# A change to a kernel

A Trainium2 kernel in raw Bass. Each change is traced through the code before it is run; then its result is given, and at the end why.

## The inputs

From the reference program:

~~~python
D_MODEL = 1024
BATCH = 1
SEQ = 512
DEPTH = 1
ROPE_THETA = 500000.0
EPS = 1e-6
Q_BLOCK = 128
NEG = -1e30
MLA_HEADS = 8
MLA_NOPE = 64
MLA_ROPE = 32
MLA_QK = MLA_NOPE + MLA_ROPE
MLA_V = 64
MLA_Q_LORA = 768
MLA_KV_LORA = 256
NSA_HEADS = 8
NSA_KV_GROUPS = 2
NSA_REP = NSA_HEADS // NSA_KV_GROUPS
NSA_HEAD = 64
NSA_ROT = NSA_HEAD // 4
CMP_LEN = 32
CMP_STRIDE = 16
CMP_HIDDEN = 256
SEL_LEN = 64
SEL_TOP = 8
SEL_Q_BLOCK = 64
WINDOW = 256
N_NSA_BRANCH = 3
FORCE_BONUS = 1e4
KV_W = NSA_KV_GROUPS * NSA_HEAD
N_BRANCH = 2
D_FF = -(-8 * D_MODEL // (3 * 256)) * 256
N_MOD = 6
IN_SIZES = (MLA_Q_LORA, MLA_KV_LORA, MLA_ROPE, NSA_HEADS * NSA_HEAD,
            KV_W, KV_W, KV_W, KV_W, KV_W, KV_W,
            NSA_HEADS * N_NSA_BRANCH, D_MODEL, D_MODEL)
D_IN = sum(IN_SIZES)
DEPTH_2 = 2
HEAD_DIM = 64
N_HEADS = D_MODEL // HEAD_DIM
N_HEADS_A = N_HEADS // 4
N_HEADS_B = N_HEADS // 4
N_HEADS_C = N_HEADS - N_HEADS_A - N_HEADS_B
WIDTH_A = N_HEADS_A * HEAD_DIM
def setup_inputs(seed=0):
    out = dict(first_inputs(seed))
    for name, value in second_inputs(seed + 1).items():
        if name != "x":
            out[name + "_2"] = value
    return out
def setup_inputs(seed=0):
    import zlib
    import numpy as np
    out = dict(_drawn_inputs(seed))
    spreads = {}
    factors = {'norm1_gain': 8.0,
     'mla_q_a_gain': 8.0,
     'mla_kv_a_gain': 8.0,
     'mla_q_gain': 8.0,
     'mla_k_gain': 8.0,
     'nsa_q_gain': 8.0,
     'nsa_kc_gain': 8.0,
     'nsa_ks_gain': 8.0,
     'nsa_kw_gain': 8.0,
     'cmp_pos_k': 8.0,
     'cmp_w1_k': 3.048,
     'cmp_w2_k': 3.172,
     'cmp_pos_v': 4.097,
     'norm2_gain': 7.092,
     'g_mix_2': 2.992,
     'lambda_k1_2': 4.108,
     'lambda_q2_2': 2.84,
     'g_diff_2': 42.848,
     'g_ffn_2': 7.945,
     'conv_b_2': 15.498,
     'g_final_2': 22.924}
    for name, (base, spread) in spreads.items():
        noise = np.random.default_rng([zlib.crc32(name.encode()), seed]).standard_normal(out[name].shape)
        drawn = base * np.exp(spread * noise) if base else spread * noise
        out[name] = __import__('jax').numpy.asarray(drawn.astype(out[name].dtype))
    for name, factor in factors.items():
        out[name] = (out[name] * factor).astype(out[name].dtype)
    return out
~~~

## The kernel

This version passes the check below. Parts that the changes do not touch are left out, as marked.

~~~python
import math
from contextlib import ExitStack
import numpy as np
import concourse.bass as bass
from concourse import mybir
D_MODEL, SEQ = 1024, 512
P = 128
KD = D_MODEL // P
TT = SEQ // P
LAYERS = 2
MLA_HEADS, MLA_NOPE, MLA_ROPE, MLA_V = 8, 64, 32, 64
MLA_QK = MLA_NOPE + MLA_ROPE
Q_LORA, KV_LORA = 768, 256
HEADS, GROUPS, HD = 8, 2, 64
REP = HEADS // GROUPS
ROT = HD // 4
CMP_LEN, CMP_STRIDE, CMP_HIDDEN = 32, 16, 256
N_CMP = (SEQ - CMP_LEN) // CMP_STRIDE + 1
# ... lines 19 to 24 left out
NEG = 1e30
N_MOD = 6
TAIL = 312
# ... lines 28 to 30 left out
DIFF = 32
# ... lines 32 to 38 left out
for _name, _n in (("norm1", KD), ("norm2", KD), ("q_a", Q_LORA // P), ("kv_a", KV_LORA // P),
                  ("mix", LAYERS * KD), ("ffn", LAYERS * KD), ("final", KD), ("ada_b", N_ADA),
                  ("conv_w", LAYERS * 3 * 2 * FB), ("conv_b", LAYERS * 2 * FB)):
    COLS[_name] = sum(n for _, n in COLS.values()), _n
NCOL = sum(n for _, n in COLS.values())
ROWS = {}
for _name, _n in (("mla_q", MLA_QK), ("mla_k", MLA_QK), ("q", HD), ("kc", HD), ("ks", HD), ("kw", HD),
                  ("diff", LAYERS * HD), ("lq1", LAYERS * DIFF), ("lk1", LAYERS * DIFF),
                  ("lq2", LAYERS * DIFF), ("lk2", LAYERS * DIFF)):
    ROWS[_name] = sum(n for _, n in ROWS.values()), _n
NROW = sum(n for _, n in ROWS.values())
# ... lines 50 to 56 stand in the diff
    a = 6.28125
    b = float(np.float32(round((2 * math.pi - a) * 2 ** 20) / 2 ** 20))
    c = float(np.float32(2 * math.pi - a - b))
    return a, b, c
def build(nc, xT_d, slabs_d, ada_d, c_d, cols_d, rows_d, consts_d, strips_d, pos_d, cpos_d,
# ... lines 62 to 66 left out
    with ctx:
        def sb(name, shape, dt=f32):
            return ctx.enter_context(nc.sbuf_tensor(name, shape, dt))
        def sem(name):
            return ctx.enter_context(nc.semaphore(name))
        xT = sb("xT", [P, KD, SEQ])
        raw = sb("raw", [P, 2, SLAB])
        w_hi = sb("w_hi", [P, 2, SLAB], f32r)
        w_lo = sb("w_lo", [P, 2, SLAB], f32r)
        aux = sb("aux", [P, 2, D_MODEL])
        cols = sb("cols", [P, NCOL])
        rows = sb("rows", [P, NROW])
        consts = sb("consts", [P, NCONST])
        strip2 = sb("strip2", [P, SEQ])
        mod = sb("mod", [P, N_ADA])
        trig = sb("trig", [P, 2, TT, N_FREQ])
        ctrig = sb("ctrig", [P, 2, ROT // 2])
        posi = sb("posi", [P, 2 * TT + 1], i32)
        stats = sb("stats", [P, 256])
        small = sb("small", [P, 64])
        zero_c = sb("zero_c", [P, 2])
        negmax = sb("negmax", [P, 8])
        rowsum = sb("rowsum", [P, 4, TT])
        arena_at = -(-nc.sbuf_base // 32) * 32
        arena_size = 122880
        sb("arena", [P, arena_size // 4])
        def at(name, offset, shape, dt=f32):
            n = 4 * int(np.prod(shape[1:]))
            assert offset + n <= arena_size, (name, offset + n)
            return nc.alloc_sbuf_tensor_at(name, shape, dt, offset=arena_at + offset)
        z_tail = at("z_tail", 0, [P, TT, TAIL])
        z = at("z", 4992, [P, 4, TT, 512])
        h_hi = at("h_hi", 37760, [P, KD, SEQ], f32r)
        h_lo = at("h_lo", 54144, [P, KD, SEQ], f32r)
        cmpw = at("cmpw", 70528, [P, 2, CMP_CHUNKS, CMP_HIDDEN])
# ... lines 102 to 108 stand in the diff
        n_rope = at("n_rope", 37760, [P, 4, HEADS * TT * ROT // 2])
        n_sq2 = at("n_sq2", 66432, [P, 2, TT * GROUPS * HD])
        l_sq = at("l_sq", 41856, [P, 512])
        c_sq = at("c_sq", 58240, [P, GROUPS * HD])
        c_rope = at("c_rope", 59264, [P, 4, GROUPS * ROT // 2])
        c_stage = at("c_stage", 50048, [P, TT, 4, 2, HD])
        c_kT = at("c_kT", 58240, [P, 4, SEQ])
        flat = at("flat", 107392, [P, 2, CMP_CHUNKS, GROUPS, N_CMP])
        c_sm = at("c_sm", 50048, [P, REP, TT, 32])
        c_p = at("c_p", 62336, [P, GROUPS, REP * TT, 32])
        c_pT = at("c_pT", 54144, [P, REP * TT, P])
        otmp_n = at("otmp_n", 68480, [P, TT, HD])
        O_nsa = at("O_nsa", 103296, [P, TT, HEADS * HD])
        cmpw2 = sb("cmpw2", [P, 2, 2, HD])
        cmpp = sb("cmpp", [P, 2, CMP_CHUNKS])
# ... lines 124 to 130 stand in the diff
        kv_m = at("kv_m", 37760, [P, TT, MLA_HEADS * (MLA_NOPE + MLA_V)])
        m_sq = at("m_sq", 54144, [P, TT * MLA_HEADS * MLA_QK])
        mk_sq = at("mk_sq", 86912, [P, TT * MLA_HEADS * MLA_QK])
# ... lines 134 to 137 left out
        qT_m = at("qT_m", 70528, [P, MLA_HEADS, SEQ])
        kT_m = at("kT_m", 86912, [P, MLA_HEADS, SEQ])
# ... lines 140 to 155 left out
        a_lo = at("a_lo", 77824, [P, FB, SEQ], f32r)
        tg, tv = aux[:, 0, 0:SEQ], aux[:, 0, SEQ:2 * SEQ]
        ta, tsg = aux[:, 1, 0:SEQ], aux[:, 1, SEQ:2 * SEQ]
# ... lines 159 to 164 stand in the diff
        otmp_2 = at("otmp_2", 120832, [P, TT, HD])
        sq_2 = at("sq_2", 116736, [P, TT * 4 * HD])
        o_hi = at("o_hi", 0, [P, KD, SEQ], f32r)
        o_lo = at("o_lo", 16384, [P, KD, SEQ], f32r)
        PS = ctx.enter_context(nc.psum_tensor("PS", [P, 8, 512], f32))
        def const(name):
            a, n = CONSTS[name]
            return consts[:, a:a + n]
        def col(name, i=0, n=1):
            a = COLS[name][0]
            return cols[:, a + i:a + i + n]
        def row(name, i=0, n=None):
            a, m = ROWS[name]
# ... lines 178 to 183 stand in the diff
        rest_loaded = sem("rest_loaded")
        ada_first_loaded = [sem(f"ada_first_loaded{q}") for q in range(4)]
        cmpw_loaded = sem("cmpw_loaded")
# ... lines 187 to 207 left out
        turned = sem("turned")
        turned_act, turned_dve = sem("turned_act"), sem("turned_dve")
# ... lines 210 to 215 left out
        def _(sp):
# ... lines 217 to 219 left out
            def load_slab(slot, n):
                src = slabs_d[n] if isinstance(n, int) else slabs_d[ds(n, 1)].rearrange("o p f -> (o p) f")
                sp.dma_start(raw[:, slot, :], src).then_inc(slab_loaded[slot], 16)
            def load_ada(slot, n):
                src = ada_d[n] if isinstance(n, int) else ada_d[ds(n, 1)].rearrange("o p f -> (o p) f")
                sp.dma_start(aux[:, slot, :], src).then_inc(ada_loaded[slot], 16)
# ... lines 226 to 229 left out
            for dst, src in ((cols[:], cols_d), (consts[:], consts_d)):
                sp.dma_start(dst, src).then_inc(const_loaded, 16)
# ... lines 232 to 235 left out
            for dst, src in ((rows[:], rows_d.partition_broadcast(P)), (strip2[:], strips_d[0]),
                             (posi[:, 0:2 * TT], pos_d), (posi[0:N_CMP, TT * 2:TT * 2 + 1], cpos_d),
                             (cmpp[:], cmpp_d), (cmpw2[:], cmpw2_d)):
                sp.dma_start(dst, src).then_inc(rest_loaded, 16)
# ... lines 240 to 270 left out
        def _(pool):
# ... lines 272 to 274 left out
            def split(slot, n, nth, first=False):
                pool.wait_ge(slab_loaded[slot], 16 * nth + 16)
                if not first:
                    pool.wait_ge(slab_used, n - 1)
                nc.gpsimd.tensor_tensor(w_hi[:, slot, :], raw[:, slot, :], zero, ALU.add).then_inc(hi_done, 1)
# ... lines 280 to 288 left out
        class Place:
            def __init__(self):
                self.meets = self.slab = self.drain = self.norms = self.bank = 0
                self.tile = self.map = self.acopies = self.dcopies = 0
                self.turn = self.turn_a = self.turn_d = self.part = self.ffn = self.conv = 0
                self.x = self.free = self.pairs = 0
        def meeting(name, eng, at_):
            def meet(n=1):
                for _ in range(n):
# ... lines 298 to 302 left out
        def slab_view(t, slot, k, n):
            return t[:, slot, 0:k * n].rearrange("p (k n) -> p k n", k=k)
# ... lines 305 to 318 left out
        def key_range(job, j):
            lo = max(0, j - 2) if job["window"] else 0
            return lo, j - lo + 1
        def job(q, k, v, out, strip=None, window=False, coef=None, mode="set"):
            return dict(q=q, k=k, v=v, out=out, strip=strip, window=window, coef=coef, mode=mode)
        def sigm(h, b):
            return z_tail[:, :, TAIL_G + 3 * h + b]
# ... lines 326 to 335 stand in the diff
                        lambda kb, h=h: kv_m[:, kb, 128 * h + 64:128 * h + 128],
# ... lines 337 to 379 stand in the diff
        c_splits = turn_split(lambda tt, i: z[:, 2, tt, 128 * i:128 * i + 128] if i < 4
                              else z[:, 3, tt, 128 * (i - 4):128 * (i - 4) + 128], c_hi, c_lo, 8,
                              [col("q_a", i) for i in range(6)] + [col("kv_a", i) for i in range(2)])
        om_splits = turn_split(lambda tt, i: O_mla[:, tt, 128 * i:128 * i + 128], OmT_hi, OmT_lo, 4)
        on_splits = turn_split(lambda tt, i: O_nsa[:, tt, 128 * i:128 * i + 128], OnT_hi, OnT_lo, 4)
        o2_splits = turn_split(lambda tt, i: O2[:, tt, 128 * i:128 * i + 128], o_hi, o_lo, 8)
        @block.tensor
        def _(pe):
# ... lines 388 to 408 left out
            def slab_tokens(slot, hi, lo, k0, nk, n, banks, halves, start, stop, ready=None,
                            banks_ready=None):
                wh, wl = slab_view(w_hi, slot, nk, n), slab_view(w_lo, slot, nk, n)
                w = n // halves
# ... lines 413 to 486 left out
            def feature_slab_fill(slot, quarter, n, hi, lo, ready=None):
                pe.wait_ge(slab_split, n + 1)
                slab_features(slot, 8, 256, lambda k: hi[:, k, :], lambda k: lo[:, k, :],
                              lambda b: 2 * quarter + b, True, True, ready=ready)
            def gates():
                ready, par = part_waits(), at_.slab % 2
                for q in range(4):
                    if q >= 2:
                        pe.wait_ge(turned_dve, at_.turn_d - (2 if q == 2 else 0))
# ... lines 496 to 501 left out
            def ffn_up():
# ... lines 503 to 512 left out
                with pe.Fori(1, FB // 4) as i:
                    pair(i, 0, True)
                    pair(i, 1, True)
                pair(FB // 4, 0, True)
# ... lines 517 to 535 stand in the diff
            def attend(jobs, ring):
                tiles = map_tiles(jobs)
                g0, m0 = at_.tile, at_.map
                copies = []
                a, d = at_.acopies, at_.dcopies
                for m, j in tiles:
                    if j == TT - 1:
                        d += 1
                        copies.append((copied_dve, d))
                    else:
                        a += 1
                        copies.append((copied_act, a))
                n = len(tiles)
                for step in range(n + VALUE_LAG):
                    if step < n:
                        m, j = tiles[step]
                        lo, nb = key_range(jobs[m], j)
                        if step >= S_BANKS:
                            pe.wait_ge(scores_masked, g0 + step - S_BANKS + 1)
                        nc.tensor.matmul(PS[:, step % S_BANKS, 0:128 * nb], jobs[m]["q"][:, 128 * j:128 * j + 128],
                                         jobs[m]["k"][:, 128 * lo:128 * (lo + nb)], start=True, stop=True
# ... lines 557 to 560 left out
                    if 0 <= u < n:
                        m, j = tiles[u]
                        lo, nb = key_range(jobs[m], j)
# ... lines 564 to 571 left out
                    if 0 <= u < n:
                        m, j = tiles[u]
                        lo, nb = key_range(jobs[m], j)
# ... lines 575 to 577 left out
                        for b in range(nb):
                            last = nc.tensor.matmul(PS[:, 6 + m % O_BANKS, 64 * j:64 * j + 64],
                                                    turned_slot(ring, u, slice(128 * b, 128 * b + 128)),
                                                    jobs[m]["v"](lo + b), start=b == 0, stop=b == nb - 1)
# ... lines 582 to 597 left out
            turn(cmp_turns)
            meet()
            meet()
            for kv in (0, 1):
                for hf in (0, 1):
                    for c in range(CMP_CHUNKS):
                        nc.tensor.matmul(PS[:, hf, 0:GROUPS * N_CMP], cmpw[:, kv, c, 128 * hf:128 * hf + 128],
                                         flat[:, kv, c, :, :], start=c == 0, stop=c == CMP_CHUNKS - 1)
                meet(2)
                for g in range(GROUPS):
                    for hf in (0, 1):
# ... lines 609 to 626 stand in the diff
                if g:
                    pe.wait_ge(c_copied, 1)
                for i in range(REP * TT):
                    last = nc.tensor.transpose(PS[0:N_CMP, 1 + i // 4, 128 * (i % 4):128 * (i % 4) + 128],
                                               c_p[:, g, i, 0:N_CMP], ident)
# ... lines 632 to 634 left out
                for i in range(REP * TT):
                    last = nc.tensor.matmul(PS[:, banks_[i // 8], 64 * (i % 8):64 * (i % 8) + 64],
                                            c_pT[0:N_CMP, i, :], c_v[0:N_CMP, g, :], start=True, stop=True)
                last.then_inc(c_valued, 1)
            meet(2)
            attend(nsa_jobs, ring_n)
            meet()
            turn(c_splits, split=True)
            base = at_.turn_d - KD
            for s in range(N_QB):
                pe.wait_ge(slab_split, at_.slab + 1)
                slab_tokens(at_.slab % 2, c_hi, c_lo, 2 * s, 2, Q_LORA, 0, 2, s == 0, s == N_QB - 1,
                            ready=lambda k: pe.wait_ge(turned_dve, base + k + 1),
                            banks_ready=(lambda tt: pe.wait_ge(turned_dve, base + 2 * tt + 2)) if s == 0 else None)
# ... lines 649 to 654 left out
            turn(mla_q_turns)
            def k_turn_ready(n):
                pe.wait_ge(mla_scaled, 1)
                if n % 2:
                    pe.wait_ge(turned_dve, q_dve + n // 2 + 1)
                else:
                    pe.wait_ge(turned_act, q_act + n // 2 + 1)
            q_act, q_dve = at_.turn_a - MLA_HEADS // 2, at_.turn_d - MLA_HEADS // 2
# ... lines 663 to 673 left out
            def om_bank_ready(b):
                if b < 4:
                    pe.wait_ge(turned_dve, on_turned - 3 + b)
# ... lines 677 to 689 left out
            for layer in range(LAYERS):
                norm(t4)
                input_tokens(f_hi, f_lo, 6)
                def two_ready(n):
                    pe.wait_ge(rotated, 5 * layer + two_turn_chunk[n] + 1)
# ... lines 695 to 702 left out
                base = at_.turn_d - 8
                project(o_hi, o_lo, N_WOUT, lambda k: pe.wait_ge(turned_dve, base + k + 1),
                        lambda b: pe.wait_ge(turned_dve, base + b + 1))
# ... lines 706 to 709 left out
        def _(act):
# ... lines 711 to 734 left out
            def evacuate(dst, n_chunks):
                with act.Fori(0, n_chunks // 2) as i:
                    for par in (0, 1):
                        act.wait_ge(slab_used, 4 * i + (at_.slab + 2 * par + 2))
# ... lines 739 to 747 stand in the diff
                for n, (_, hi, lo, gain) in enumerate(items):
                    act.wait_ge(turned, at_.turn + n + 1)
                    A(hi, PS[:, (bank0 + n) % 8, :], ACT.Copy, scale=1.0 if gain is None else gain).then_inc(turned_act, 1)
                at_.turn += len(items)
            def root(v, d):
                A(v, v, ACT.Sqrt, scale=1.0 / d, bias=eps_c[0:v.shape[0]])
            def attend(jobs, ring):
# ... lines 755 to 757 left out
                for step in range(n + TURN_LAG):
                    if step < n:
                        m, j = tiles[step]
                        _, nb = key_range(jobs[m], j)
# ... lines 762 to 764 left out
                        A(probs_slot(ring, step, slice(0, 128 * nb)), masked_slot(ring, step, 128 * nb), ACT.Exp,
                          scale=-1.0,
# ... lines 767 to 769 left out
                    if u >= 0 and tiles[u][1] != TT - 1:
                        _, nb = key_range(jobs[tiles[u][0]], tiles[u][1])
# ... lines 772 to 785 left out
            A(z_tail[:], PS[:, 0:4, 0:TAIL], ACT.Copy).then_inc(banks_drained, 1)
            at_.slab += N_TAIL
            meet()
            A(z_tail[:, :, TAIL_G:TAIL_G + 24], z_tail[:, :, TAIL_G:TAIL_G + 24], ACT.Sigmoid)
            meet()
            turn(cmp_turns)
            meet()
            A(trig[:].rearrange("p c t f -> p (c t f)"), trig[:].rearrange("p c t f -> p (c t f)"), ACT.Sin)
            A(ctrig[0:N_CMP, :, :], ctrig[0:N_CMP, :, :], ACT.Sin)
            act.wait_ge(cmpw_loaded, 16)
            meet()
            for kv in (0, 1):
                if kv == 0:
                    A(n_sq[:], z[:, 0, :, :].rearrange("p t f -> p (t f)"), ACT.Square).then_inc(heads_sq, 1)
                    A(n_sq2[:, 0, :], z[:, 1, :, 256:384], ACT.Square)
                    A(n_sq2[:, 1, :], z_tail[:, :, 0:128], ACT.Square).then_inc(heads_sq, 1)
                    act.wait_ge(heads_sum, 1)
                    A(stats[:, 0:48], stats[:, 0:48], ACT.Sqrt, scale=1.0 / HD, bias=eps_c).then_inc(heads_root, 1)
                    for tt in range(TT):
                        for i, sl in enumerate((z[:, 2, tt, :], z[:, 3, tt, 0:256], z[:, 3, tt, 256:512])):
                            last = A(l_sq[:, 0:sl.shape[1]], sl, ACT.Square,
                                     accum_out=stats[:, 100 + 4 * i + tt:101 + 4 * i + tt])
                            act.drain()
                    act.drain().then_inc(latents_sq, 1)
                else:
                    act.wait_ge(latents_sum, 1)
                    root(stats[:, 100:104], Q_LORA)
                    A(stats[:, 108:112], stats[:, 108:112], ACT.Sqrt, scale=1.0 / KV_LORA, bias=eps_c
                      ).then_inc(latents_root, 1)
                meet()
                A(c_hid[:], PS[:, 0:2, 0:GROUPS * N_CMP], ACT.Silu)
                meet(2)
                A((c_v if kv else c_k)[0:N_CMP, :, :].rearrange("p g d -> p (g d)"), PS[0:N_CMP, 2, 0:GROUPS * HD],
                  ACT.Copy)
                meet()
# ... lines 821 to 827 stand in the diff
            for g in range(GROUPS):
                act.wait_ge(c_shifted, g + 1)
                A(c_p[:, g, :, 0:N_CMP], c_sm[:, :, :, 0:N_CMP].rearrange("p r t n -> p (r t) n"), ACT.Exp,
                  scale=-1.0).then_inc(c_probs, 1)
# ... lines 832 to 834 left out
                A(c_pT[0:N_CMP, :, :].rearrange("p i q -> p (i q)"),
                  PS[0:N_CMP, 1:5, :].rearrange("p b f -> p (b f)"), ACT.Copy).then_inc(c_copied, 1)
            meet(2)
            attend(nsa_jobs, ring_n)
# ... lines 839 to 841 left out
            for tt in (0, 1):
                A(q_m[:, tt, :].rearrange("p (a b) -> p a b", a=2), PS[:, 2 * tt:2 * tt + 2, 0:Q_LORA // 2], ACT.Copy)
            meet()
            A(m_sq[:], q_m[:].rearrange("p t f -> p (t f)"), ACT.Square).then_inc(mla_sq, 1)
            act.wait_ge(mla_sum, 1)
            A(stats[:, 0:32], stats[:, 0:32], ACT.Sqrt, scale=1.0 / MLA_QK, bias=eps_c).then_inc(mla_root, 1)
            act.wait_ge(slab_used, at_.slab + N_QB + N_KVB)
            for tt in range(TT):
                A(kv_m[:, tt, :].rearrange("p (a b) -> p a b", a=2), PS[:, 2 * tt:2 * tt + 2, :], ACT.Copy)
            A(k_m[:, :, :, MLA_NOPE:MLA_QK],
              z_tail[:, :, TAIL_PE:TAIL].unsqueeze(2).to_broadcast([P, TT, MLA_HEADS, MLA_ROPE]), ACT.Copy)
            act.drain()
            A(k_m[:, :, :, 0:MLA_NOPE],
              kv_m[:].rearrange("p t (h d) -> p t h d", d=MLA_NOPE + MLA_V)[:, :, :, 0:MLA_NOPE], ACT.Copy)
            act.drain()
            A(mk_sq[:], k_m[:].rearrange("p t h d -> p (t h d)"), ACT.Square).then_inc(mla_sq, 1)
            meet()
            turn(mla_q_turns)
            act.wait_ge(mla_sum, 2)
            A(stats[:, 32:64], stats[:, 32:64], ACT.Sqrt, scale=1.0 / MLA_QK, bias=eps_c).then_inc(mla_root, 1)
            turn(mla_k_turns)
# ... lines 863 to 908 left out
            for layer in range(LAYERS):
# ... lines 910 to 920 left out
                A(stats[:, 0:16], stats[:, 0:16], ACT.Sqrt, scale=1.0 / HD, bias=eps_c).then_inc(diff_root, 1)
# ... lines 922 to 927 left out
        def _(dve):
# ... lines 929 to 933 left out
            def low_part(k, t, hi, lo, shift=None):
# ... lines 935 to 938 left out
                else:
                    V.scalar_tensor_tensor(out=lo[:, k, :], in0=t[:, k, :], scalar=shift[:, k:k + 1],
                                           in1=hi[:, k, :].bitcast(f32), op0=ALU.add, op1=ALU.subtract
                                           ).then_inc(part_low, 1)
            def norm(t, hi, lo, scale, shift=None):
# ... lines 944 to 946 left out
                for k in range(KD + 1):
                    if k < KD:
                        V.scalar_tensor_tensor(out=t[:, k, :], in0=xT[:, k, :], scalar=scale[:, k:k + 1],
                                               in1=t[:, KD, :], op0=ALU.mult, op1=ALU.mult
                                               ).then_inc(part_ready, 1)
                    if hi is not None and k > 0:
                        low_part(k - 1, t, hi, lo, shift)
# ... lines 954 to 962 left out
            def residual(n, t, factor=None):
                at_.slab += n
                def use(k):
# ... lines 966 to 971 left out
                    if k in (3, 5, 7):
                        pair = k - 3
                        dve.wait_ge(sq_ready, KD * at_.norms + pair + 2)
                        V.tensor_tensor(t[:, pair + 1, :], t[:, pair + 1, :], t[:, pair, :], ALU.add
# ... lines 976 to 984 stand in the diff
                for n, (_, hi, lo, gain) in enumerate(items):
                    dve.wait_ge(turned_act, at_.turn_a + n + 1)
                    V.scalar_tensor_tensor(out=lo, in0=PS[:, (bank0 + n) % 8, :], scalar=1.0 if gain is None else gain,
                                           in1=hi.bitcast(f32), op0=ALU.mult, op1=ALU.subtract
                                           ).then_inc(turned_dve, 1)
                at_.turn += len(items)
# ... lines 991 to 997 stand in the diff
                then(V.tensor_scalar(k, k, magic, None, ALU.subtract))
                for part in two_pi_parts():
                    then(V.scalar_tensor_tensor(out=ang, in0=k, scalar=-part, in1=ang, op0=ALU.mult, op1=ALU.add))
# ... lines 1001 to 1004 left out
            def rotate(x1, x2, cosv, sinv, tmp, n):
                shape = list(x1.shape)
                c, s = (v.unsqueeze(2).to_broadcast(shape) for v in (cosv, sinv))
                a, b, e, f = (tmp[0:shape[0], i, 0:n].rearrange("p (t h f) -> p t h f", t=shape[1], h=shape[2])
# ... lines 1009 to 1015 left out
            def scale_heads(x, inv, gain, d0=0):
                shape = list(x.shape)
                then(V.tensor_tensor(x, x, inv.rearrange("p (t h) -> p t h", t=shape[1]).unsqueeze(3)
                                     .to_broadcast(shape), ALU.mult))
                part = x[:, :, :, d0:]
                then(V.tensor_tensor(part, part, gain[0:shape[0], d0:].unsqueeze(1).unsqueeze(1)
                                     .to_broadcast(list(part.shape)), ALU.mult))
            def attend(jobs, ring):
# ... lines 1024 to 1026 left out
                for step in range(n + TAKE_LAG):
                    if step < n:
                        m, j = tiles[step]
                        _, nb = key_range(jobs[m], j)
# ... lines 1031 to 1039 left out
                    if 0 <= u < n and tiles[u][1] == TT - 1:
                        _, nb = key_range(jobs[tiles[u][0]], tiles[u][1])
# ... lines 1042 to 1111 left out
            src = z[:, 1, :, 0:256].rearrange("p t (i d) -> p t i d", i=4)
# ... lines 1113 to 1117 left out
            for kv in (0, 1):
                for half in (0, 1):
                    ps_ = slice(64 * half, 64 * half + 64)
                    for g in range(GROUPS):
                        v = c_kT[ps_, 2 * kv + g, :].rearrange("p (n m two) -> p m n two", m=8, two=2)
                        for mh in (0, 1):
                            V.tensor_tensor(flat[ps_, kv, 8 * mh:8 * mh + 8, g, :], v[:, :, mh:mh + N_CMP, half],
                                            cmpp[ps_, kv, 8 * mh:8 * mh + 8].unsqueeze(2)
                                            .to_broadcast([64, 8, N_CMP]), ALU.add)
# ... lines 1127 to 1129 left out
            def norm_heads(x, a, n, gain, c, s, tmp=n_rope):
                pn = x.shape[0]
                scale_heads(x, stats[0:pn, a:a + n], row(gain))
                rotate(x[:, :, :, 0:half], x[:, :, :, half:ROT], c, s, tmp, n * half)
            for kv in (0, 1):
# ... lines 1135 to 1145 left out
                else:
# ... lines 1147 to 1150 left out
                    norm_heads(z_tail[:, :, 0:128].rearrange("p t (h d) -> p t h d", d=HD), 40, 8, "kw", cosn, sinn)
                    dve.wait_ge(latents_root, 1)
                    then(V.reciprocal(stats[:, 100:112], stats[:, 100:112]))
                    for tt in range(TT):
                        V.tensor_scalar(z[:, 2, tt, :], z[:, 2, tt, :], stats[:, 100 + tt:101 + tt], None, ALU.mult)
                        V.tensor_scalar(z[:, 3, tt, 0:256], z[:, 3, tt, 0:256], stats[:, 100 + tt:101 + tt], None,
                                        ALU.mult)
                        V.tensor_scalar(z[:, 3, tt, 256:512], z[:, 3, tt, 256:512], stats[:, 108 + tt:109 + tt],
                                        None, ALU.mult)
                meet(4)
            meet()
# ... lines 1162 to 1168 stand in the diff
                       c_rope)
            meet(3)
            sums = stats[:, 80:112].rearrange("p (g r t) -> p g r t", g=GROUPS, r=REP)
            cm = const("cmask").rearrange("p (t n) -> p t n", t=TT)
            for g in range(GROUPS):
# ... lines 1174 to 1176 left out
                sv = PS[:, 7 * g, :].rearrange("p (r t n) -> p r t n", r=REP, t=TT)[:, :, :, 0:N_CMP]
                mv = c_sm[:, :, :, 0:N_CMP]
                for r in range(REP):
# ... lines 1180 to 1184 left out
                then(V.tensor_tensor(mvf, mvf, mn.unsqueeze(2).to_broadcast([P, REP * TT, N_CMP]), ALU.subtract
                                     ).then_inc(c_shifted, 1))
            for g in range(GROUPS):
# ... lines 1188 to 1190 left out
                then(V.tensor_reduce(out=s2, in_=c_p[:, g, :, 0:N_CMP], op=ALU.add, axis=AX.X))
                then(V.reciprocal(s2, s2))
                then(V.tensor_tensor(s3, s3, const("rowvalid").unsqueeze(1).to_broadcast([P, REP, TT]), ALU.mult))
                for r in range(REP):
                    V.tensor_tensor(s3[:, r, :], s3[:, r, :], sigm(g * REP + r, 0), ALU.mult)
# ... lines 1196 to 1198 left out
                for r in range(REP):
                    h = g * REP + r
# ... lines 1201 to 1303 left out
            for layer in range(LAYERS):
# ... lines 1305 to 1307 left out
                for chunk, parts in enumerate((((0, 8, DIFF), (256, 8, DIFF)), ((256, 4, HD),), ((0, 4, HD),),
                                               ((0, 8, HD),), ((0, 8, HD),))):
                    dve.wait_ge(banks_drained, drained + chunk + 1)
# ... lines 1311 to 1360 left out
def host_arrays(a):
# ... lines 1362 to 1397 left out
    cmp_end = np.arange(N_CMP) * CMP_STRIDE + CMP_LEN - 1
    out = {
        "xT": a["x"].reshape(SEQ, KD, P).transpose(2, 1, 0),
        "slabs": np.stack(stream),
        "ada": a["ada_w"][0].T.reshape(N_ADA, P, D_MODEL),
        "c": a["c"].reshape(-1),
        "cols": np.concatenate([column(col_src[n]) for n in COLS], 1),
        "rows": np.concatenate([row_src[n].reshape(-1) for n in ROWS]),
        "consts": shape_constants(),
        "strips": mask_strips(),
        "pos": np.concatenate([column(pos), column(pos2)], 1).astype(np.int32),
        "cpos": pos[cmp_end].reshape(-1, 1).astype(np.int32),
        "cmpw": np.stack([a[n][0].reshape(CMP_CHUNKS, P, CMP_HIDDEN).transpose(1, 0, 2)
                          for n in ("cmp_w1_k", "cmp_w1_v")], 1),
        "cmpp": np.stack([a[n][0].reshape(CMP_CHUNKS, P).T for n in ("cmp_pos_k", "cmp_pos_v")], 1),
        "cmpw2": np.stack([a[n][0].reshape(2, P, HD).transpose(1, 0, 2) for n in ("cmp_w2_k", "cmp_w2_v")], 1),
    }
    return {f"{k}_dram": np.ascontiguousarray(v) for k, v in out.items()}
def mask_strips():
    dist = np.arange(P)[:, None] - (np.arange(SEQ)[None, :] - (SEQ - P))
    window = np.where((dist >= 0) & (dist < WINDOW), 0.0, NEG)
    count = (dist <= 128).astype(int) + (dist % 4 == 0) + (dist % 16 == 0)
    dilated = np.where((dist >= 0) & (count > 0), -np.log(np.maximum(count, 1)), NEG)
    return np.stack([window, dilated]).astype(np.float32)
def shape_constants():
# ... lines 1423 to 1431 stand in the diff
~~~

## The check

Each version is built for the chip and then run in the instruction-level simulator with its race detector on. The run must end, and the outputs must be finite and agree with the reference within bounds. A version can fail by a data race, a semaphore race, a deadlock, NaN or inf, wrong values, a read of memory that it has not written, or a refusal by the build. The simulator fills memory that was never written with NaN and refuses most reads of bytes that still belong to an earlier tile.

## Change 1, to the kernel above

~~~diff
--- before.py
+++ after.py
@@ -50,7 +50,7 @@
 N_FREQ = MLA_ROPE // 2 + ROT // 2
 CONSTS = {}
 for _name, _n in (("ident", P), ("mean", P), ("freq", N_FREQ), ("rowvalid", TT), ("cmask", TT * N_CMP),
-                  ("causal", SEQ)):
+                  ("causal", SEQ), ("halves", 2), ("quarters", 4)):
     CONSTS[_name] = sum(n for _, n in CONSTS.values()), _n
 NCONST = sum(n for _, n in CONSTS.values())
 def two_pi_parts():
@@ -102,7 +102,7 @@
         t1 = at("t1", 4992, [P, KD + 1, SEQ])
         crow = at("crow", 115328, [P, D_MODEL])
         ada_first = at("ada_first", 37760, [P, 2 * KD, D_MODEL])
-        qT_n = at("qT_n", 37760, [P, 4, SEQ])
+        qT_n = at("qT_n", 70528, [P, HEADS, SEQ])
         kT_n = at("kT_n", 45952, [P, 2, SEQ])
         ring_n = at("ring_n", 50048, [P, 9, SEQ])
         n_sq = at("n_sq", 50048, [P, HEADS * TT * HD])
@@ -124,7 +124,7 @@
         c_hid = sb("c_hid", [P, 2, GROUPS * N_CMP])
         c_k = sb("c_k", [P, GROUPS, HD])
         c_v = sb("c_v", [P, GROUPS, HD])
-        c_kkT = sb("c_kkT", [P, N_CMP])
+        c_kkT = at("c_kkT", 122368, [P, N_CMP])
         q_m = at("q_m", 4992, [P, TT, MLA_HEADS * MLA_QK])
         ring_m = at("ring_m", 4992, [P, 9, SEQ])
         k_m = at("k_m", 21376, [P, TT, MLA_HEADS, MLA_QK])
@@ -159,6 +159,8 @@
         z2 = at("z2", 32768, [P, 6, TT, 512])
         t4 = at("t4", 81920, [P, KD + 1, SEQ])
         T2 = at("T2", 0, [P, 16, SEQ])
+        T2a = at("T2a", 57344, [P, 8, SEQ])
+        T2b = aux[:].rearrange("p a (b s) -> p (a b) s", s=SEQ)
         ring_2 = at("ring_2", 81920, [P, 9, SEQ])
         rope_2 = at("rope_2", 81920, [P, 4, 512])
         O2 = at("O2", 100352, [P, TT, D_MODEL])
@@ -178,6 +180,7 @@
             return rows[:, a + i:a + i + (n or m)]
         ident, mean_w = const("ident"), const("mean")
         causal = const("causal")
+        halves, quarters = const("halves"), const("quarters")
         eps_c = small[:, 0:1]
         lam_c = small[:, 2:3]
         const_loaded, crow_loaded, x_loaded = sem("const_loaded"), sem("crow_loaded"), sem("x_loaded")
@@ -326,10 +329,10 @@
         nsa_jobs = []
         for r in range(REP):
             for g in range(GROUPS):
-                h, lo = g * REP + r, 64 * g
+                h = g * REP + r
                 for b, kslot, v in ((1, 0, lambda kb, g=g: z[:, 1, kb, 384 + 64 * g:448 + 64 * g]),
                                     (2, 1, lambda kb, g=g: z_tail[:, kb, TAIL_VW + 64 * g:TAIL_VW + 64 + 64 * g])):
-                    nsa_jobs.append(job(qT_n[lo:lo + 64, r, :], kT_n[lo:lo + 64, kslot, :], v,
+                    nsa_jobs.append(job(qT_n[:, 2 * r + g, :], kT_n[:, kslot, :], v,
                                         O_nsa[:, :, 64 * h:64 * h + 64], strip2[:] if b == 2 else causal,
                                         window=b == 2, coef=sigm(h, b), mode="add"))
         mla_jobs = [job(qT_m[0:MLA_QK, h, :], kT_m[0:MLA_QK, h, :],
@@ -337,43 +340,49 @@
                         O_mla[:, :, 64 * h:64 * h + 64], causal) for h in range(MLA_HEADS)]
         two_jobs = []
         for h in range(8):
-            lo = 64 * (h % 2)
-            two_jobs.append(job(T2[lo:lo + 64, 8 + h // 2, :], T2[lo:lo + 64, 12 + h // 2, :],
+            two_jobs.append(job(T2[:, h, :], T2[:, 8 + h // 2, :],
                                 lambda kb, h=h: z2[:, 5, kb, 64 * h:64 * h + 64],
                                 O2[:, :, 64 * h:64 * h + 64], strip2[:]))
         for h in range(4):
-            lo = 64 * (h % 2)
-            two_jobs.append(job(T2[lo:lo + 64, 4 + h // 2, :], T2[lo:lo + 64, 6 + h // 2, :],
+            two_jobs.append(job(T2[:, 12 + h, :], T2b[:, h // 2, :],
                                 lambda kb, h=h: z2[:, 2, kb, 256 + 64 * h:320 + 64 * h],
                                 O2[:, :, 512 + 64 * h:576 + 64 * h], causal))
         for h in range(4):
             for c in range(2):
-                at0 = (2 * h + c) % 4 * DIFF
-                two_jobs.append(job(T2[at0:at0 + DIFF, h // 2, :], T2[at0:at0 + DIFF, 2 + h // 2, :],
+                two_jobs.append(job(T2a[:, 2 * h + c, :], T2b[:, 2 + h // 2, :],
                                     lambda kb, h=h: z2[:, 1, kb, 64 * h:64 * h + 64],
                                     O2[:, :, 768 + 64 * h:832 + 64 * h], causal,
                                     coef="lam" if c else None, mode="sub" if c else "set"))
-        def nsa_turns():
-            out = [(lambda tt, r=r: z[:, 0, tt, 128 * r:128 * r + 128], P, qT_n[:, r, :], -HD ** -0.5)
-                   for r in range(REP)]
-            out.append((lambda tt: z[:, 1, tt, 256:384], P, kT_n[:, 0, :], 1.0))
-            out.append((lambda tt: z_tail[:, tt, 0:128], P, kT_n[:, 1, :], 1.0))
+        def whole(n, src, w, dst, scale):
+            return (src, w, [(dst, scale)], []) if n % 2 == 0 else (src, w, [], [(dst, scale)])
+        def apart(src, slots, slot0, masks):
+            parts = [(slots[:, slot0 + i, :], masks[:, i:i + 1]) for i in range(masks.shape[1])]
+            return src, P, parts[0::2], parts[1::2]
+        def turned_counts(items):
+            out, a, d = [], 0, 0
+            for _, _, acts, dves in items:
+                a, d = a + len(acts), d + len(dves)
+                out.append((a, d))
             return out
-        cmp_turns = [(lambda tt, i=i: c_stage[:, tt, i, :, :], P, c_kT[:, i, :], 1.0) for i in range(4)]
+        nsa_turns = [apart(lambda tt, r=r: z[:, 0, tt, 128 * r:128 * r + 128], qT_n, 2 * r, halves)
+                     for r in range(REP)]
+        nsa_turns.append(whole(0, lambda tt: z[:, 1, tt, 256:384], P, kT_n[:, 0, :], 1.0))
+        nsa_turns.append(whole(1, lambda tt: z_tail[:, tt, 0:128], P, kT_n[:, 1, :], 1.0))
+        cmp_turns = [whole(i, lambda tt, i=i: c_stage[:, tt, i, :, :], P, c_kT[:, i, :], 1.0) for i in range(4)]
         mla_q_turns, mla_k_turns = [], []
         for h in range(MLA_HEADS):
-            mla_q_turns.append((lambda tt, h=h: q_m[:, tt, MLA_QK * h:MLA_QK * h + MLA_QK], MLA_QK,
-                              qT_m[0:MLA_QK, h, :], -MLA_QK ** -0.5))
-            mla_k_turns.append((lambda tt, h=h: k_m[:, tt, h, :], MLA_QK, kT_m[0:MLA_QK, h, :], 1.0))
-        two_turns, two_turn_chunk = [], []
-        for slot, (chunk, at0, n, scale) in zip(
-                (0, 2, 4, 6, 8, 12),
-                ((0, 0, 2, -DIFF ** -0.5), (0, 256, 2, 1.0), (1, 256, 2, -HD ** -0.5), (2, 0, 2, 1.0),
-                 (3, 0, 4, -HD ** -0.5), (4, 0, 4, 1.0))):
-            for i in range(n):
-                two_turns.append((lambda tt, c=chunk, a=at0 + 128 * i: z2[:, c, tt, a:a + 128], P,
-                                  T2[:, slot + i, :], scale))
-                two_turn_chunk.append(chunk)
+            mla_q_turns.append(whole(h, lambda tt, h=h: q_m[:, tt, MLA_QK * h:MLA_QK * h + MLA_QK], MLA_QK,
+                                     qT_m[0:MLA_QK, h, :], -MLA_QK ** -0.5))
+            mla_k_turns.append(whole(h, lambda tt, h=h: k_m[:, tt, h, :], MLA_QK, kT_m[0:MLA_QK, h, :], 1.0))
+        def two_src(chunk, at0):
+            return lambda tt: z2[:, chunk, tt, at0:at0 + 128]
+        two_turns = [apart(two_src(3, 128 * i), T2, 2 * i, halves) for i in range(4)]
+        two_turns += [whole(i, two_src(4, 128 * i), P, T2[:, 8 + i, :], 1.0) for i in range(4)]
+        two_turns += [apart(two_src(1, 256 + 128 * i), T2, 12 + 2 * i, halves) for i in range(2)]
+        two_turns += [whole(i, two_src(2, 128 * i), P, T2b[:, i, :], 1.0) for i in range(2)]
+        two_turns += [apart(two_src(0, 128 * i), T2a, 4 * i, quarters) for i in range(2)]
+        two_turns += [whole(i, two_src(0, 256 + 128 * i), P, T2b[:, 2 + i, :], 1.0) for i in range(2)]
+        two_turn_chunk = [3] * 4 + [4] * 4 + [1] * 2 + [2] * 2 + [0] * 4
         def turn_split(src, hi, lo, n, gains=None):
             return [(lambda tt, i=i: src(tt, i), hi[:, i, :], lo[:, i, :], gains[i] if gains else None)
                     for i in range(n)]
@@ -517,19 +526,26 @@
                 at_.slab += N_UP
                 at_.ffn += FB
             def turn(items, split=False, bank0=0, ready=None):
+                counts = None if split else turned_counts(items)
                 for n, it in enumerate(items):
                     src, w = it[0], (P if split else it[1])
                     if ready:
                         ready(n)
-                    if n >= 8:
+                    if n >= 8 and split:
                         pe.wait_ge(turned_dve if n % 2 else turned_act,
                                    (at_.turn_d if n % 2 else at_.turn_a) + (n - 8) // 2 + 1)
+                    elif n >= 8:
+                        _, _, acts, dves = items[n - 8]
+                        if acts:
+                            pe.wait_ge(turned_act, at_.turn_a + counts[n - 8][0])
+                        if dves:
+                            pe.wait_ge(turned_dve, at_.turn_d + counts[n - 8][1])
                     for tt in range(TT):
                         last = nc.tensor.transpose(PS[0:w, (bank0 + n) % 8, 128 * tt:128 * tt + 128], src(tt), ident)
                     last.then_inc(turned, 1)
                 at_.turn += len(items)
-                at_.turn_a += len(items) if split else (len(items) + 1) // 2
-                at_.turn_d += len(items) if split else len(items) // 2
+                at_.turn_a += len(items) if split else counts[-1][0]
+                at_.turn_d += len(items) if split else counts[-1][1]
             def release_clock(n):
                 for _ in range(n):
                     nc.tensor.matmul(PS[:, 7, :], ident, causal, start=True, stop=True)
@@ -609,18 +625,17 @@
                         nc.tensor.matmul(PS[0:N_CMP, 2, HD * g:HD * g + HD], c_hid[:, hf, N_CMP * g:N_CMP * g + N_CMP],
                                          cmpw2[:, kv, hf, :], start=hf == 0, stop=hf == 1)
                 meet(2)
-            turn(nsa_turns())
+            turn(nsa_turns)
             meet(4)
             nc.tensor.transpose(PS[:, 7, 0:N_CMP], c_k[0:N_CMP, :, :].rearrange("p g d -> p (g d)"),
                                 ident[0:N_CMP, 0:N_CMP])
             meet(2)
             for g in range(GROUPS):
-                lo = 64 * g
                 for i in range(REP * TT):
                     r, tt = divmod(i, TT)
                     last = nc.tensor.matmul(PS[:, 7 * g, 32 * i:32 * i + N_CMP],
-                                            qT_n[lo:lo + 64, r, 128 * tt:128 * tt + 128],
-                                            c_kkT[lo:lo + 64, :], start=True, stop=True)
+                                            qT_n[:, 2 * r + g, 128 * tt:128 * tt + 128],
+                                            c_kkT[:], start=True, stop=True)
                 last.then_inc(c_scored, 1)
             for g in range(GROUPS):
                 pe.wait_ge(c_probs, g + 1)
@@ -739,9 +754,10 @@
                         A(dst(2 * i + par), PS[:, 4 * par:4 * par + 4, :], ACT.Copy).then_inc(banks_drained, 1)
                 at_.slab += 2 * n_chunks
             def turn(items):
-                for n, (_, w, dst, scale) in enumerate(items):
-                    if n % 2 == 0:
+                for n, (_, w, acts, _) in enumerate(items):
+                    if acts:
                         act.wait_ge(turned, at_.turn + n + 1)
+                    for dst, scale in acts:
                         A(dst, PS[0:w, n % 8, :], ACT.Copy, scale=scale).then_inc(turned_act, 1)
                 at_.turn += len(items)
             def turn_split_high(items, bank0=0):
@@ -821,7 +837,7 @@
             A(c_sq[0:N_CMP, :], c_k[0:N_CMP, :, :].rearrange("p g d -> p (g d)"), ACT.Square)
             meet(2)
             root(stats[0:N_CMP, 48:50], HD)
-            turn(nsa_turns())
+            turn(nsa_turns)
             meet(3)
             A(c_kkT[:], PS[:, 7, 0:N_CMP], ACT.Copy)
             meet()
@@ -976,9 +992,10 @@
                                         ).then_inc(pair_ready, 1)
                 banks(use)
             def turn(items):
-                for n, (_, w, dst, scale) in enumerate(items):
-                    if n % 2:
+                for n, (_, w, _, dves) in enumerate(items):
+                    if dves:
                         dve.wait_ge(turned, at_.turn + n + 1)
+                    for dst, scale in dves:
                         V.tensor_scalar(dst, PS[0:w, n % 8, :], scale, None, ALU.mult).then_inc(turned_dve, 1)
                 at_.turn += len(items)
             def turn_split_low(items, bank0=0):
@@ -991,7 +1008,7 @@
                 at_.turn_a += len(items)
             def turn_counted(items):
                 turn(items)
-                at_.turn_a += (len(items) + 1) // 2
+                at_.turn_a += turned_counts(items)[-1][0]
             def reduce_angles(ang, k, cosv, sinv):
                 magic = 1.5 * 2.0 ** 23
                 then(V.tensor_scalar(k, ang, 1.0 / (2 * math.pi), magic, ALU.mult, ALU.add))
@@ -1162,7 +1179,7 @@
             V.tensor_reduce(out=stats[0:N_CMP, 48:50], in_=c_sq[0:N_CMP, :].rearrange("p (a d) -> p a d", d=HD),
                             op=ALU.add, axis=AX.X)
             meet()
-            turn_counted(nsa_turns())
+            turn_counted(nsa_turns)
             meet()
             then(V.reciprocal(stats[0:N_CMP, 48:50], stats[0:N_CMP, 48:50]))
             norm_heads(c_k[0:N_CMP, :, :].unsqueeze(1), 48, 2, "kc", ctrig[0:N_CMP, 0:1, :], ctrig[0:N_CMP, 1:2, :],
@@ -1423,9 +1440,12 @@
     token = np.arange(SEQ).reshape(TT, P).T
     ends = np.arange(N_CMP) * CMP_STRIDE + CMP_LEN - 1
     dist = np.arange(P)[:, None] - (np.arange(SEQ)[None, :] - (SEQ - P))
+    row = np.arange(P)[:, None]
     freq = np.concatenate([THETA ** (-np.arange(0, MLA_ROPE, 2) / MLA_ROPE), THETA ** (-np.arange(0, ROT, 2) / ROT)])
     parts = {"ident": np.eye(P), "mean": np.full((P, P), 1.0 / D_MODEL),
              "freq": np.broadcast_to(freq, (P, N_FREQ)), "rowvalid": token >= ends[0],
              "cmask": np.where(ends <= token[:, :, None], 0.0, NEG).reshape(P, -1),
-             "causal": np.where(dist >= 0, 0.0, NEG)}
+             "causal": np.where(dist >= 0, 0.0, NEG),
+             "halves": np.where(row // HD == np.arange(2), -HD ** -0.5, 0.0),
+             "quarters": np.where(row // DIFF == np.arange(4), -DIFF ** -0.5, 0.0)}
     return np.concatenate([np.asarray(parts[n], np.float32) for n in CONSTS], 1)
~~~

### Trace

1. Hunks in order.
 - CONSTS gains `halves` (2) and `quarters` (4).
 - `qT_n` becomes [P, 8, SEQ] at 70528.
 - `c_kkT` moves into the arena at 122368.
 - New views `T2a` (57344) and `T2b` (over `aux`), and names `halves, quarters`.
 - NSA and second-block jobs use all 128 partitions.
 - Turn items become (src, w, acts, dves); `nsa_turns` is now a list; `two_turns` is reordered.
 - PE `turn` waits by `turned_counts`.
 - The compressed-score matmuls use full partitions.
 - ACT and DVE `turn` loop over their own parts; `turn_counted` follows.
 - The host builds the two masks.

2. Constants. `shape_constants` concatenates by CONSTS order and each part is (P, n): `row // HD == np.arange(2)` is (128, 2), the quarters are (128, 4). SBUF grows 24 bytes per partition for `consts` and loses 124 for `c_kkT`. The DMA of `consts` is the existing one on `const_loaded`, long before any turn.

3. `qT_n` bytes: 8·512·4 = 16384, so 70528..86912. `cmpw` begins at 70528 too. Does a turn overwrite weights still being read? The last read of `cmpw` is the kv = 1 matmul group, ahead of `turn(nsa_turns)` on PE. ACT and DVE write only after `wait_ge(turned, at_.turn + n + 1)`, and matmuls complete in program order, as the Trainium skill's TensorE page states. Neighbours: `n_sq2` ends at 66432 + 4096 = 70528; `otmp_n` ends at 69504; `ring_n` ends at 68480; `O_nsa` starts at 103296. `qT_m` shares 70528 but belongs to the MLA phase, after the NSA attention. The places of `c_hi` and `c_lo` are left out; `turn(c_splits)` comes after attend and a meet.

4. `c_kkT`: 31·4 = 124 bytes, 122368..122492, below 122880. The printed neighbours `otmp_2` (ends 121856), `crow` (119424) and `flat` (115328) miss it; `a_lo` (77824..122880) covers it, but belongs to the feed-forward, after the scores. `A(c_kkT[:], PS[:, 7, 0:N_CMP], ...)` writes all 128 partitions from a transpose that fills all 128, followed by a meet before the scores.

5. NSA values. Item r transposes columns 128r..128r+127 of z chunk 0, with group g in rows 64g. `apart(..., qT_n, 2 * r, halves)` writes slot 2r (mask 0, ACT) and slot 2r+1 (mask 1, DVE). The job reads slot 2r+g. With r = 3, g = 1 that is slot 7, rows 64..127 times -1/8 and zeros elsewhere, so contracting 128 rows with `kT_n[:, kslot, :]` gives the old 64-row product. The compressed scores use the same slots against `c_kkT[:]`, group rows alike. Scale and sign match the old `-HD ** -0.5`.

6. Second block values. Heads h < 8: items i = 0..3 write T2 slots 2i and 2i+1, keys go to 8+i, and jobs read `T2[:, h, :]` and `T2[:, 8 + h // 2, :]`. For h = 5: slot 5 from item 2, key slot 10. The next four use slots 12+h with keys `T2b[:, h // 2, :]`. The differential ones use `T2a[:, 2h + c, :]`: h = 3, c = 1 gives slot 7, item 1 quarter 3, key `T2b[:, 3, :]`, columns 384..511 of chunk 0; rows 96..127 agree with the old `at0` of 96. The chunk numbers match the removed table: 3, 4, 1, 2, 0, 0.

7. Does `T2a` destroy live data? z2 chunks are 8192 bytes from 32768, so chunks 3 and 4 occupy 57344..73728, exactly `T2a`. They are sources for items 0..7; `T2a` is written for items 12 and 13, after `turned` reaches 13 or 14. Those transposes are earlier on PE, hence complete. The values read chunks 5, 2 and 1, untouched. The reordering exists for this.

8. `T2b` is `aux`, 2·1024 viewed as 4·512. Its other users are the ada loads of the first block and `tg, tv, ta, tsg` of the feed-forward. `norm(t4)` and `input_tokens` of a layer follow the residual of the previous feed-forward, and the next feed-forward follows the output projection. The waits of that region are partly left out; the data dependence printed here separates the uses.

9. Readiness order. Item 0 now waits `rotated` at 5·layer + 4 and items 4..7 at 5·layer + 5. The DVE loop handles chunks 0..4 in order with no printed dependence on turns, so no cycle appears. Items 0..7 wait for later chunks than before, so bank reuse is no weaker.

10. Counts. `two_turns`: after item 3 (4, 4); after 7 (6, 6); after 9 (8, 8); after 11 (9, 9); after 13 (13, 13); after 15 (14, 14). Item 8 reuses bank 0 and waits for both (1, 1); item 12 reuses bank 4, whose item was a whole ACT one, count (5, 4), and waits ACT 5; item 15 waits DVE 6. PE adds 14 and 14; `turn_counted` adds 14 on DVE for ACT. MLA lists alternate as before, 4 and 4, so `q_act` and `q_dve` hold. Split turns keep the old rule.

11. Operands: ACT Copy with a [P, 1] scale is already used with `gain`; DVE `tensor_scalar` takes a [P, 1] pointer. Both are fp32, with a single PSUM tensor input on DVE.

12. What about one bank read by two engines? For an `apart` item ACT and DVE both pass on `turned` and read `PS[0:w, n % 8, :]` with nothing between them. The skill's PSUM page says two engines on one bank and quadrant collide, reads against reads included. Formerly each item had one reader, and `turn_split_low` waits on `turned_act`. For the chip this is a genuine hazard. Whether it fails here depends on the check treating two reads as a conflict: neither read alters bytes, so an ordinary race test sees none, and values in the simulator stay right. Tile-style bank serialization is absent in raw code, so this remains open.

13. Weighing. Layout, masks, counts and lifetimes agree. The riskiest new memory reuse is `T2a` over z2 chunks 3 and 4, closed by `act.wait_ge(turned, at_.turn + n + 1)` and `dve.wait_ge(turned, at_.turn + n + 1)`. The one outstanding fault is the shared-bank read of step 12, which would be B if read pairs count. The forecast leans to a pass, with B as the alternative.

Verdict before the run: it passes the check (chance of passing: 64 in 100).

### Result

The version failed with a data race.

~~~text
PsumBankConflict: PSUM bank conflict (core 0): DVE READ(PS) and the earlier Activation READ(PS) both use PSUM bank 0, partitions 0-31, and nothing orders them: the earlier instruction is Activation instruction #55 and engine DVE is only synchronized with Activation instructions through #53.
Prior Instruction I-9335 : ACT Activation wait:S[turned]>=5 out=[dt.float32@qT_n_57_set:[[4096, 128], [1, 512]]] in=[dt.float32@PS_set:[[4096, 128], [1, 512]], 0, dt.float32@consts_set+920:[[926, 128], [1, 1]], 0] func=ActivationFunctionType.Copy  update:S[turned_act]++1
Current Instruction I-11973 : DVE TensorScalarPtr wait:S[turned]>=5 out=[dt.float32@qT_n_57_set+512:[[4096, 128], [1, 512]]] in=[dt.float32@PS_set:[[4096, 128], [1, 512]], dt.float32@consts_set+921:[[926, 128], [1, 1]]] op0=AluOpType.mult reverse0=False op1=AluOpType.bypass reverse1=False apply_transpose=False is_tensor_scalar_addr=False is_scalar_tensor_tensor=False is_tensor_tensor_scan=False negate_second_output=False  update:S[turned_dve]++1
~~~

## Trying a fix

Step 12 found it. DVE's TensorScalarPtr and ACT instruction #55 both read bank 0 after only `turned` >= 5, for qT_n slots 1 and 0. DVE must wait for ACT's count, as `turn_split_low` does; the shared DVE `turn` mends `two_turns` too.

~~~diff
--- before.py
+++ after.py
@@ -993,7 +993,10 @@
                 banks(use)
             def turn(items):
-                for n, (_, w, _, dves) in enumerate(items):
+                counts = turned_counts(items)
+                for n, (_, w, acts, dves) in enumerate(items):
                     if dves:
                         dve.wait_ge(turned, at_.turn + n + 1)
+                    if acts and dves:
+                        dve.wait_ge(turned_act, at_.turn_a + counts[n][0])
                     for dst, scale in dves:
                         V.tensor_scalar(dst, PS[0:w, n % 8, :], scale, None, ALU.mult).then_inc(turned_dve, 1)
~~~

For each shared item DVE now starts only after all ACT reads of that bank; a quarters item counts two. ACT's `turn` has no wait of its own on DVE, and PE's waits on `turned_dve` there are for items eight back, so no cycle arises. PE already waits for both before it reuses a bank. The risks are that `at_.turn_a` on DVE is stale after a left-out call, or that the unprinted order around `two_turns` or `aux` hides a second fault. A pass is likelier. Chance of passing: 77 in 100.

The patched version passed the check.

The run bears out the wait on `turned_act` as a cure: DVE's reads of a shared item now follow ACT's, though the patched version was not run on a chip. "DVE must wait for ACT's count" is too strong: `apart` could instead give all of an item's parts to one engine. No run tested `two_turns` alone. The forecast's worry about a stale `at_.turn_a` did not show; some of the calls that keep that count on DVE are left out, so the passing run is the only evidence for it.

## Why change 1 failed

The deciding rule is on the Trainium skill's PSUM page: two different engines may not access one bank × quadrant at once, a ScalarE read with a VectorE read included. One PE increment releases both readers and orders neither behind the other. Before the change, `if n % 2 == 0` on ACT and `if n % 2` on DVE kept one reader per bank.

A chip would be exposed too: the page measured `PSUM_COLLISION`, status 1004, and mostly wrong data for colliding readers whose streams overlap. This kernel was not run on a chip.

The trace in hindsight. Step 12 found the pair and the rule, then set them aside: "neither read alters bytes, so an ordinary race test sees none". That was assumed. The page it cited says reads against reads included and wrong data for the readers. Together with `act.wait_ge(turned, at_.turn + n + 1)` and `dve.wait_ge(turned, at_.turn + n + 1)` on one n, this made a failure by a race the better forecast beforehand. Step 13 then ranked an admitted hazard below a pass.

Step 8 closed the `aux` reuse on "data dependence", although raw code orders these uses only by its waits and drains, some of them left out; the patched version keeps `T2b` and passes. Step 11 checked each operand's engine singly, which does not settle sharing. The recounted pairs in step 10 hold: (4, 4), (6, 6), (8, 8), (9, 9), (13, 13), (14, 14).

To carry over. When a change lets two different engines among TensorE, ScalarE and VectorE access one PSUM bank in the same 32-partition quadrant, look for a chain of semaphore waits that orders the two accesses, reads included: one producer semaphore awaited by both does not order them.
